# A change to a kernel

A Trainium2 kernel in Tile for eight cores. Each change is traced through the code before it is run; then its result is given, and at the end why.

## The inputs

From the reference program:

~~~python
D_MODEL = 1024
BATCH = 1
SEQ = 1024
DEPTH = 2
HEAD_DIM = 64
GRID_W = 64
RMS_EPS = 1e-6
NEG = -1e30
A_HEADS = 8
B_HEADS = 8
DILATED_BRANCHES = ((128, 1), (512, 4), (2048, 16))
WIN_BLOCK = 128
NA_ROWS = 8
NA_COLS = 16
C_HEADS = 16
Q_LORA = 384
KV_LORA = 128
QK_NOPE = 64
QK_ROPE = 32
V_DIM = 64
ROPE_THETA = 10000.0
Q_BLOCK = 128
T5_BUCKETS = 32
T5_MAX_DIST = 1024
T5_HEADS = max(A_HEADS, C_HEADS)
D_FF = -(-8 * D_MODEL // (3 * 256)) * 256
N_EVEN = (DEPTH + 1) // 2
N_ODD = DEPTH // 2
kernel_name = "hybrid_dilated_natten_mla_encoder"
_drawn_inputs = setup_float32
def setup_float32(seed: int = 0) -> dict:
    key = jax.random.key(0)
    ks = jax.random.split(key, 20)
    f32 = jnp.float32
    def w(k, shape, fan_in):
        return jax.random.normal(k, shape, f32) * (fan_in ** -0.5)
    def gain(k, shape):
        return 1.0 + 0.01 * jax.random.normal(k, shape, f32)
    mix_a_b = (A_HEADS + B_HEADS) * HEAD_DIM
    return {
        "x": jax.random.normal(ks[0], (BATCH, SEQ, D_MODEL), f32),
        "t5_table": 0.1 * jax.random.normal(ks[1], (T5_BUCKETS, T5_HEADS), f32),
        "attn_norm": gain(ks[2], (DEPTH, D_MODEL)),
        "ffn_norm": gain(ks[3], (DEPTH, D_MODEL)),
        "even_w_in": w(ks[4], (N_EVEN, D_MODEL, 3 * mix_a_b), D_MODEL),
        "na_rpb": 0.1 * jax.random.normal(ks[5], (N_EVEN, B_HEADS, 2 * NA_ROWS - 1, 2 * NA_COLS - 1), f32),
        "even_w_out": w(ks[6], (N_EVEN, mix_a_b, D_MODEL), mix_a_b),
        "odd_w_in": w(ks[7], (N_ODD, D_MODEL, Q_LORA + KV_LORA + QK_ROPE), D_MODEL),
        "mla_q_norm": gain(ks[8], (N_ODD, Q_LORA)),
        "mla_w_uq": w(ks[9], (N_ODD, Q_LORA, C_HEADS * (QK_NOPE + QK_ROPE)), Q_LORA),
        "mla_kv_norm": gain(ks[10], (N_ODD, KV_LORA)),
        "mla_w_uk": w(ks[11], (N_ODD, KV_LORA, C_HEADS * QK_NOPE), KV_LORA),
        "mla_w_uv": w(ks[12], (N_ODD, KV_LORA, C_HEADS * V_DIM), KV_LORA),
        "odd_w_out": w(ks[13], (N_ODD, C_HEADS * V_DIM, D_MODEL), C_HEADS * V_DIM),
        "ffn_w_gate": w(ks[14], (DEPTH, D_MODEL, D_FF), D_MODEL),
        "ffn_w_up": w(ks[15], (DEPTH, D_MODEL, D_FF), D_MODEL),
        "ffn_w_down": w(ks[16], (DEPTH, D_FF, D_MODEL), D_FF),
        "final_norm": gain(ks[17], (D_MODEL,)),
    }
def setup_float32(seed=0):
    import zlib
    import numpy as np
    out = dict(_drawn_inputs(seed))
    spreads = {}
    factors = {'t5_table': 4.676,
     'attn_norm': 8.0,
     'ffn_norm': 5.646,
     'na_rpb': 4.706,
     'mla_q_norm': 8.0,
     'mla_kv_norm': 8.0,
     'final_norm': 5.748}
    for name, (base, spread) in spreads.items():
        noise = np.random.default_rng([zlib.crc32(name.encode()), seed]).standard_normal(out[name].shape)
        drawn = base * np.exp(spread * noise) if base else spread * noise
        out[name] = __import__('jax').numpy.asarray(drawn.astype(out[name].dtype))
    for name, factor in factors.items():
        out[name] = (out[name] * factor).astype(out[name].dtype)
    return out
def setup_inputs():
    return {k: jnp.asarray(v).astype(jnp.bfloat16) for k, v in setup_float32(0).items()}
~~~

## The kernel

This version passes the check below. Parts that the changes do not touch are left out, as marked.

~~~python
import math
from contextlib import ExitStack
import numpy as np
import concourse.bass as bass
from concourse import mybir
from concourse.masks import make_identity
from concourse.replica_groups import get_cc_xor_peer_info
BF = mybir.dt.bfloat16
FH = mybir.dt.float16
F32 = mybir.dt.float32
FR = mybir.dt.float32r
ALU = mybir.AluOpType
ACTF = mybir.ActivationFunctionType
GROUPS = [list(range(8))]
BIG = 60000.0
EPS = 1e-6
S = 1024
R1, R2 = 5, 6
def input_shard_spec():
    ax = ("core_a", "core_b", "hbm")
    return {
        "na_rpb": (None, ax, None, None),
        "mla_w_uq": (None, None, ax),
        "mla_w_uk": (None, None, ax),
        "mla_w_uv": (None, None, ax),
    }
def _bucket(rel):
    n = np.abs(rel)
    nf = np.maximum(n, 8).astype(np.float32)
    large = 8 + (np.log(nf / np.float32(8)) / np.float32(math.log(128)) * 8).astype(np.int32)
    large = np.minimum(large, 15)
    return np.where(rel > 0, 16, 0) + np.where(n < 8, n, large)
def _consts():
    rel = np.arange(2048) - 1023
    bk = _bucket(rel)
    oh = np.zeros((34, 2048), np.float16)
    oh[bk, np.arange(2048)] = -1.0
    a = np.abs(rel)
    cnt = (a <= 64).astype(int) + ((a <= 256) & (rel % 4 == 0)) + (rel % 16 == 0)
    cadd = np.where(cnt > 0, -np.log(np.maximum(cnt, 1)), BIG).astype(np.float32)
    oh[32] = cadd
    oh[33] = cadd - oh[32].astype(np.float32)
    c = np.arange(64)
    c0 = np.clip(c - 8, 0, 48)
    ok = (c[None] >= c0[:, None]) & (c[None] < c0[:, None] + 16)
    cm = np.where(ok, 0.0, BIG).astype(np.float32)
    cm = np.ascontiguousarray(np.concatenate([cm, cm], 0)[::-1])
    pos = np.arange(S, dtype=np.float32)
    fr = (10000.0 ** (-np.arange(0, 32, 2, dtype=np.float32) / 32)).astype(np.float32)
    ang = pos[:, None] * fr[None]
    cos, sin = np.cos(ang).astype(np.float32), np.sin(ang).astype(np.float32)
    ktab = np.concatenate([cos, cos, -sin, sin], 1).astype(np.float32)
    sc = -(96.0**-0.5)
    qtab = (sc * np.concatenate([cos, cos, -sin, sin], 1).T).astype(np.float32)
    return oh, cm, np.ascontiguousarray(ktab), np.ascontiguousarray(qtab)
def kernel(tc, ins, outs):
    nc = tc.nc
# ... lines 58 to 62 left out
    f_d = nc.dram_tensor("f_scratch", [3, 2048], FH)
    r_d = nc.dram_tensor("r_scratch", [15, 192], FH)
    x_d = ins["x"][0]
    out = outs[0]
    pid = nc.sync.partition_id()
    PE = mybir.EngineType.PE
    DVE = mybir.EngineType.DVE
    ACT = mybir.EngineType.Activation
    POOL = mybir.EngineType.Pool
    with ExitStack() as es:
        cst = es.enter_context(tc.sbuf_pool(name="cst", bufs=1))
        ring1 = es.enter_context(tc.sbuf_pool(name="ring1", bufs=R1))
        wk = es.enter_context(tc.sbuf_pool(name="wk", bufs=1))
        ps = es.enter_context(tc.psum_pool(name="ps", bufs=1))
        ph0 = ExitStack()
        p0 = ph0.enter_context(tc.sbuf_pool(name="p0", bufs=1))
        rot = {"a": 0}
        def ps_a(name, shape=(128, 2, 512)):
            rot["a"] ^= 1
            return ps.tile(list(shape), F32, tag=f"a{1 - rot['a']}", bufs=1, name=name)
        def ps_o(shape, name):
            return ps.tile(shape, F32, tag="o", bufs=2, name=name)
        def ps_t(shape, dt, name):
            return ps.tile(shape, dt, tag="t", bufs=2, name=name)
        g0b = cst.tile([128, 8], BF, name="g0b")
        nc.sync.dma_start(out=g0b[:], in_=ins["attn_norm"][0].rearrange("(c p) -> p c", p=128))
        wv = ins["even_w_in"][0].rearrange("(c p) (i h d) -> p c i h d", p=128, i=6, h=8)
        wraw = p0.tile([128, 8, 6, 64], BF, name="wraw")
        xown = cst.tile([128, 1024], BF, name="xown")
        nc.sync.dma_start(out=xown[:], in_=x_d[bass.ds(pid * 128, 128), :])
        def load_w(i, after=None):
            d = nc.sync.dma_start(out=wraw[:, :, i, :], in_=wv[:, :, i, bass.ds(pid, 1), :].rearrange("p c h d -> p c (h d)"))
            if after is not None:
                hold(d, after)
        def hold(d, after):
            tc.add_manual_dep(d.ins, after.ins.name, mybir.DependencyInfo(mybir.DependencyClass.Sync, mybir.DependencyReason.DATA), reason="pace")
        tb = cst.tile([34, 3], BF, name="tb")
        nc.gpsimd.memset(tb[32:34, 0:1], 1.0)
        nc.gpsimd.memset(tb[32:34, 1:3], 0.0)
        load_w(0)
        load_w(1)
        nc.sync.dma_start(out=tb[0:32, 0:1], in_=ins["t5_table"][:, bass.ds(pid, 1)])
        nc.sync.dma_start(out=tb[0:32, 1:3], in_=ins["t5_table"][:, bass.ds(pid * 2, 2)])
        oh = p0.tile([34, 2048], FH, tag="a4", name="oh")
        nc.gpsimd.dma_start(out=oh[:], in_=oh_d[:, :])
        rpb = p0.tile([15, 31], BF, name="rpb")
        nc.sync.dma_start(out=rpb[:], in_=ins["na_rpb"][0, 0])
        cm = cst.tile([128, 64], F32, name="cm")
        nc.sync.dma_start(out=cm[:], in_=cm_d[:, :])
        wtile = cst.tile([128, 512], BF, name="wtile")
        nc.vector.memset(wtile[:], 1.0)
        def warm(n):
            t = ps_t([128, 512], F32, "warm")
            for _ in range(n):
                nc.tensor.matmul(t[:], wtile[:, 0:128], wtile[:], start=True, stop=True)
        identb = cst.tile([128, 128], BF, name="identb")
        identh = cst.tile([128, 128], FH, name="identh")
        make_identity(nc, identb[:])
        nc.gpsimd.tensor_copy(identh[:], identb[:])
        identr = cst.tile([128, 128], FH, name="identr")
        nc.gpsimd.memset(identr[:], 0.0)
        nc.gpsimd.affine_select(out=identr[:], in_=identr[:], compare_op=ALU.not_equal, fill=1.0, base=-127, pattern=[[1, 128]], channel_multiplier=1)
        nhalf = cst.tile([128, 8], F32, name="nhalf")
        nc.gpsimd.memset(nhalf[:], -0.5)
        g2 = cst.tile([128, 8, 2, 1], F32, name="g2")
        def prstd(dst, ms, add):
            t = wk.tile([128, 1], F32, tag="pw", bufs=3, name="pw")
            nc.gpsimd.tensor_scalar(t[:], ms, add, None, ALU.add)
            nc.gpsimd.tensor_tensor(dst, t[:], nhalf[:, 0:1], ALU.pow)
        sqj = wk.tile([128, 1024], BF, tag="sqj", name="sqj")
        ssq_own = cst.tile([128, 1], F32, name="ssq_own")
        GW = [512, 512, 512, 512, 512, 256]
        DR = [8, 8, 6]
        NRING = R1 + R2
        plan, W, ring = [], {}, {"issued": 0, "done": 0}
        ring2 = []
        ALLP = slice(0, 128)
        def pump(limit=99, after=None):
            n = 0
            while ring["issued"] < len(plan) and ring["issued"] - ring["done"] < NRING and n < limit:
                i = ring["issued"]
                if i % NRING >= R1 and not ring2:
                    return
                key, shape, parts = plan[i]
                if i % NRING < R1:
                    t = ring1.tile([128, 4096], BF, tag="w", name=f"w{i}")
                else:
                    t = ring2[-1].tile([128, 4096], BF, tag="w2", bufs=R2, name=f"w{i}")
                w = t[:, 0:shape[0] * shape[1]].rearrange("p (a b) -> p a b", a=shape[0])
                for pp_, src in parts:
                    d = nc.sync.dma_start(out=w[pp_], in_=src)
                    if after is not None:
                        tc.add_manual_dep(d.ins, after.ins.name, mybir.DependencyInfo(mybir.DependencyClass.Sync, mybir.DependencyReason.DATA), reason="pace")
                W[key] = w
                ring["issued"] += 1
                n += 1
        def pump_to(total):
            pump(max(0, total - ring["issued"]))
        for l in range(2):
# ... lines 162 to 171 left out
            wu = ins["ffn_w_up"][l].rearrange("(c p) f -> p c f", p=128)
            wd = ins["ffn_w_down"][l].rearrange("(f p) n -> p f n", p=128)
            o = 0
            for i, n in enumerate(GW):
                plan.append((("g", l, i), (8, n), [(ALLP, wg[:, :, o:o + n])]))
                plan.append((("u", l, i), (8, n), [(ALLP, wu[:, :, o:o + n])]))
                o += n
            for half in range(2):
                o = 0
                for i, n in enumerate(DR):
                    plan.append((("d", l, half, i), (n, 512), [(ALLP, wd[:, o:o + n, half * 512:half * 512 + 512])]))
                    o += n
        xT = p0.tile([128, 8, 8, 128], FR, name="xT")
        xTo = p0.tile([128, 8, 128], FR, name="xTo")
        xTb = xT[:].bitcast(BF)
        wqk = p0.tile([128, 2, 8, 128], FR, name="wqk")
        wvh = p0.tile([128, 8, 2, 64], FH, name="wvh")
        qk = [ps_a("qkA")]
        A, B = slice(0, 64), slice(64, 128)
        def fold(h, c):
            ks = slice(2 * c, 2 * c + 2)
            nc.vector.tensor_tensor(wqk[:, h, ks, :].rearrange("p k (i d) -> p k i d", i=2), wraw[:, ks, 3 * h:3 * h + 2, :], g2[:, ks].to_broadcast([128, 2, 2, 64]), ALU.mult)
        def qk_mm(h, hf, dst):
            for kc in range(8):
                nc.tensor.matmul(dst, wqk[:, h, kc, :], xT[:, hf * 4:hf * 4 + 4, kc, :], start=(kc == 0), stop=(kc == 7))
        f_sb = p0.tile([3, 2048], FH, tag="c4", name="f_sb")
        vs = cst.tile([128, 8, 2, 65], FH, tag="v", name="vs")
        nc.gpsimd.memset(vs[:, :, :, 64:65], 1.0)
        es.enter_context(tc.manual_schedule(engines={PE, DVE, ACT, POOL}))
        nc.vector.tensor_scalar(g2[:, :, 0, 0], g0b[:], -0.125, None, ALU.mult)
        nc.vector.tensor_copy(g2[:, :, 1, 0], g0b[:])
        warm(11)
        strips = [cst.tile([128, 1920], FH, name=f"strip{i}") for i in range(3)]
        def bias_mm(i):
            fp = ps_o([128, 512], "fp")
            nc.tensor.matmul(fp[0:3, :], tb[:], oh[:, i * 512:(i + 1) * 512], start=True, stop=True)
            nc.scalar.copy(f_sb[:, i * 512:(i + 1) * 512], fp[0:3, :])
        rst_all = cst.tile([128, 8, 1], F32, name="rst_all")
        rst_own = cst.tile([128, 1], F32, name="rst_own")
        for half in range(2):
            tp = ps_t([128, 4, 128], BF, "tp")
            for c in range(4):
                kc = half * 4 + c
                nc.tensor.transpose(tp[:, c, :], xown[:, kc * 128:kc * 128 + 128], identb[:])
            if half == 0:
                nc.vector.tensor_copy(xTo[:, 0:4, :], tp[:])
            else:
                gate = nc.scalar.copy(xTo[:, 4:8, :], tp[:])
        nc.scalar.activation(sqj[:], xown[:], ACTF.Square, scale=1.0 / 32.0, accum_out=ssq_own[:])
        for i in (2, 5, 3, 4):
            load_w(i, gate)
        for c in range(4):
            fold(0, c)
        with tc.collective(replica_groups=GROUPS, shared_outs=[xT[:], rst_all[:]], sems=2) as cc:
            inc0 = cc.remote_dma_broadcast_einops(xT[:], xTo[:], remote_sem=cc.sems[0], repeat="R p c f -> S p R c f")
            prstd(rst_own[:], ssq_own[:], EPS)
            inc1 = cc.remote_dma_broadcast_einops(rst_all[:], rst_own[:], remote_sem=cc.sems[1], repeat="R p f -> S p R f")
            cc.wait_inc(cc.sems[0], inc0, acquire=[xT[:]])
            cc.wait_inc(cc.sems[1], inc1, acquire=[rst_all[:]])
        for i in range(4):
            bias_mm(i)
        nc.sync.dma_start(out=f_d[:, :], in_=f_sb[:])
        nc.sync.dma_start(out=strips[0][:], in_=bass.AP(f_d, 0, [[1, 128], [1, 1920]]))
        warm(4)
        rsp = cst.tile([128, 2, 8], BF, name="rsp")
        nc.gpsimd.tensor_copy(rsp[:, 0, :], rst_all[:, :, 0])
        nc.gpsimd.tensor_tensor(rsp[:, 1, :], rst_all[:, :, 0], rsp[:, 0, :], ALU.subtract)
        rstb = p0.tile([128, 1024], F32, name="rstb")
        qk_mm(0, 0, qk[0][:, 0, :])
        for i in range(2):
            bp = ps_o([128, 512], "bp")
            for j in range(4):
                for e in range(2):
                    nc.tensor.matmul(bp[:, j * 128:(j + 1) * 128], rsp[:, e, i * 4 + j:i * 4 + j + 1].to_broadcast([128, 128]), identb[:], start=(e == 0), stop=(e == 1))
            nc.scalar.copy(rstb[:, i * 512:(i + 1) * 512], bp[:])
        qk_mm(0, 1, qk[0][:, 1, :])
        for j in range(4):
            fold(1, j)
        rp = p0.tile([15, 192], FH, name="rp")
        nc.gpsimd.memset(rp[:], 0.0)
        nc.gpsimd.tensor_scalar(rp[:, 80:111], rpb[:], -1.0, None, ALU.mult)
        nc.sync.dma_start(out=r_d[:, :], in_=rp[:])
        sb_ = cst.tile([128, 16, 64], FH, name="sb_")
        nc.gpsimd.memset(sb_[64:128, 15, :], BIG)
        nc.gpsimd.memset(sb_[0:64, 0, :], BIG)
        rsrc = bass.AP(r_d, 32, [[1, 64], [192, 15], [1, 64]])
        nc.sync.dma_start(out=sb_[64:128, 0:15, :], in_=rsrc)
        nc.sync.dma_start(out=sb_[0:64, 1:16, :], in_=rsrc)
        sbi = cst.tile([128, 10, 64], FH, name="sbi")
        def strip_b():
            nc.gpsimd.tensor_tensor(sb_[0:64, 1:16], sb_[0:64, 1:16], cm[0:64, None, :].to_broadcast([64, 15, 64]), ALU.add)
            nc.gpsimd.tensor_tensor(sb_[64:128, 0:15], sb_[64:128, 0:15], cm[64:128, None, :].to_broadcast([64, 15, 64]), ALU.add)
            nc.gpsimd.tensor_copy(sbi[:], sb_[:, 3:13, :])
            nc.gpsimd.memset(sbi[64:128, 8, :], BIG)
            nc.gpsimd.memset(sbi[0:64, 0, :], BIG)
            nc.gpsimd.memset(sbi[:, 9, :], BIG)
        def rev(ap):
            n = ap.shape[1] // 128
            return bass.AP(ap.tensor, ap.offset + 127, [list(ap.ap[0]), [128, n], [-1, 128]])
        qst = [cst.tile([128, 1024], BF, tag=f"q{h}", name=f"qst{h}") for h in range(2)]
        khs = [cst.tile([128, 1024], BF, tag=f"k{h}", name=f"khs{h}") for h in range(2)]
        kls = [cst.tile([128, 1024], BF, tag=f"kl{h}", name=f"kls{h}") for h in range(2)]
        def t128(ap):
            return ap.rearrange("p (a b) -> p a b", b=128)
        qkf = {}
        def split_a(h, hf, src):
            cs = slice(hf * 512, hf * 512 + 512)
            f = qkf[h, hf] = p0.tile([128, 512], F32, name=f"qkf{h}{hf}")
            nc.vector.tensor_tensor(f[:], src, rstb[:, cs], ALU.mult)
            nc.scalar.copy(khs[h][B, cs], f[B])
            nc.scalar.copy(rev(qst[h][A, cs]), t128(f[A]))
        def split_k(eng, h, hf):
            cs = slice(hf * 512, hf * 512 + 512)
            nc.gpsimd.tensor_copy(khs[h][A, cs], khs[h][B, cs])
            eng.tensor_tensor(kls[h][B, cs], qkf[h, hf][B], khs[h][B, cs], ALU.subtract)
            nc.gpsimd.tensor_copy(kls[h][A, cs], kls[h][B, cs])
        def split_q(eng, h, hf):
            cs = slice(hf * 512, hf * 512 + 512)
            eng.tensor_tensor(rev(qst[h][B, cs]), t128(qkf[h, hf][A]), rev(qst[h][A, cs]), ALU.subtract)
        def v_proj(i):
            vp = ps_o([128, 4, 2, 64], "vp")
            for j in range(4):
                r = i * 4 + j
                for kc in range(8):
                    nc.tensor.matmul(vp[:, j], xTb[:, r, kc, 1::2], wvh[:, kc, :, :], start=(kc == 0), stop=(kc == 7))
            for j in range(4):
                r = i * 4 + j
                nc.scalar.activation(vs[:, r, :, 0:64], vp[:, j], ACTF.Copy, scale=rst_all[:, r, :])
        split_a(0, 0, qk[0][:, 0, :])
        split_k(nc.vector, 0, 0)
        split_q(nc.vector, 0, 0)
        split_a(0, 1, qk[0][:, 1, :])
        split_k(nc.vector, 0, 1)
        nc.gpsimd.tensor_tensor(wvh[:], wraw[:, :, 2::3, :], g2[:, :, 1:2].to_broadcast([128, 8, 2, 64]), ALU.mult)
        qkb = [ps_t([128, 512], F32, f"qkb{i}") for i in range(2)]
        qk_mm(1, 0, qkb[0][:])
        for i in (1, 2):
            nc.sync.dma_start(out=strips[i][:], in_=bass.AP(f_d, i * 2048, [[1, 128], [1, 1920]]))
        def mid0(i):
            if i == 0:
                qk_mm(1, 1, qkb[1][:])
                strip_b()
            elif i < 3:
                v_proj(i - 1)
        def end0(i):
            if i < 2:
                split_a(1, i, qkb[i][:])
                split_k(nc.gpsimd, 1, i)
            elif i == 2:
                split_q(nc.vector, 0, 1)
                split_q(nc.gpsimd, 1, 0)
                split_q(nc.gpsimd, 1, 1)
            elif i == 6:
                open_p1()
        gains = {}
        def load_gain(key, ap):
            g = cst.tile([128, 1024], BF, name=f"gain_{key}")
            nc.sync.dma_start(out=g[:], in_=ap.rearrange("(o n) -> o n", o=1).to_broadcast([128, 1024]))
            gains[key] = g
        gq = cst.tile([128, 4], BF, name="gq")
        kt = cst.tile([128, 64], F32, name="kt")
        L1 = {}
        def open_p1():
            ph0.close()
            p1 = es.enter_context(tc.sbuf_pool(name="p1", bufs=1, reuse_waits="tile"))
            ring2.append(p1)
            L1["w1"] = p1.tile([128, 8, 544], BF, name="w1")
            L1["wuq"] = p1.tile([128, 3, 2, 128], BF, name="wuq")
            L1["wuk"] = p1.tile([128, 128], BF, name="wuk")
            L1["wuv"] = p1.tile([128, 128], BF, name="wuv")
            L1["qt"] = p1.tile([128, 1024], F32, name="qt")
            L1["GK"] = p1.tile([128, 8, 2, 128], FH, name="GK")
            L1["GQ"] = p1.tile([128, 8, 3, 128], FH, name="GQ")
            pump_to(8)
            nc.gpsimd.memset(L1["qt"][0:64, :], -(96.0 ** -0.5))
        def load_l1():
            nc.sync.dma_start(out=L1["w1"][:], in_=ins["odd_w_in"][0].rearrange("(c p) n -> p c n", p=128))
            uqv = ins["mla_w_uq"][0].rearrange("(c p) (h n) -> p c h n", p=128, h=2)
            for c in range(3):
                nc.sync.dma_start(out=L1["wuq"][:, c, :, 0:96], in_=uqv[:, c])
                nc.sync.dma_start(out=L1["wuq"][:, c, :, 96:112], in_=uqv[:, c, :, 80:96])
                nc.sync.dma_start(out=L1["wuq"][:, c, :, 112:128], in_=uqv[:, c, :, 64:80])
            nc.sync.dma_start(out=L1["wuk"][:], in_=ins["mla_w_uk"][0])
            nc.sync.dma_start(out=L1["wuv"][:], in_=ins["mla_w_uv"][0])
            nc.sync.dma_start(out=gq[:, 0:3], in_=ins["mla_q_norm"][0].rearrange("(c p) -> p c", p=128))
            nc.sync.dma_start(out=gq[:, 3:4], in_=ins["mla_kv_norm"][0].rearrange("(c p) -> p c", p=128))
            nc.sync.dma_start(out=kt[:], in_=ktab_d[bass.ds(pid * 128, 128), :])
            nc.sync.dma_start(out=L1["qt"][64:128, :], in_=qtab_d[:, :])
            load_gain("a1", ins["attn_norm"][1])
        load_gain("f0", ins["ffn_norm"][0])
        pump()
        def attention(ot, units, mid=None, end=None):
            oall = {}
            def stage1(u):
                w = u["w"]
                sp = ps.tile([128, 2, 512], F32, tag=u["slot"], bufs=1, name="s")
                spf = sp[:].rearrange("p a b -> p (a b)")
                u["scores"](spf)
                sb = wk.tile([128, 1024], F32, tag="sbs", bufs=3, name="sbs")
                nm = wk.tile([128, 1], F32, tag="nm", bufs=4, name="nm")
                nc.vector.tensor_tensor_reduce(sb[:, 0:w], spf[:, 0:w], u["strip"], 1.0, 3.0e38, ALU.add, ALU.min, nm[:])
                u["sb"], u["nm"] = sb, nm
            def stage1b(u):
                w = u["w"]
                p = wk.tile([128, 1024], FH, tag="p", bufs=3, name="p")
                nc.scalar.activation(p[:, 0:w], u["sb"][:, 0:w], ACTF.Exp, bias=u["nm"][:], scale=-1.0)
                u["p"] = p
            def stage2(u):
                nk = u["w"] // 128
                pt = ps_t([128, 8, 128], FH, "pt")
                for c in range(nk):
                    nc.tensor.transpose(pt[:, c, :], u["p"][:, c * 128:(c + 1) * 128], identh[:])
                pts = wk.tile([128, 8, 128], FH, tag="pts", bufs=3, name="pts")
                if u["evac"] == "v":
                    nc.vector.tensor_copy(pts[:, 0:nk, :], pt[:, 0:nk, :])
                else:
                    nc.scalar.copy(pts[:, 0:nk, :], pt[:, 0:nk, :])
                u["pts"] = pts
            def stage3(u):
                nk = u["w"] // 128
                t, h = u["t"], u["h"]
                if t not in oall:
                    oall[t] = wk.tile([128, 2, 64], FH, tag="oall", bufs=9, name="oall")
                op = ps_o([128, 65], "op")
                for c in range(nk):
                    nc.tensor.matmul(op[:], u["pts"][:, c, :], u["v"](c), start=(c == 0), stop=(c == nk - 1))
                rd = wk.tile([128, 1], F32, tag="rd", bufs=4, name="rd")
                nc.vector.reciprocal(rd[:], op[:, 64:65])
                if u["norm"] == "a":
                    nc.scalar.activation(oall[t][:, h, :], op[:, 0:64], ACTF.Copy, scale=rd[:])
                else:
                    nc.vector.tensor_scalar(oall[t][:, h, :], op[:, 0:64], rd[:], None, ALU.mult)
            def stage4(u):
                if u["h"] == 1:
                    tq = ps_o([128, 128], "tq")
                    nc.tensor.matmul(tq[:], oall[u["t"]][:].rearrange("p a d -> p (a d)"), identr[:], start=True, stop=True)
                    nc.scalar.copy(ot[:, u["t"], :], tq[:])
            n = len(units)
            for i in range(n + 4):
# ... lines 411 to 424 left out
        def exchange(ot, got):
            with tc.collective(replica_groups=GROUPS, shared_outs=[got[:]], sems=1) as cc:
                inc = cc.remote_dma_broadcast_einops(got[:], ot[:], remote_sem=cc.sems[0], rearrange="R p S f -> S p R f")
                cc.wait_inc(cc.sems[0], inc, acquire=[got[:]])
        NB = [(0, 512, 7), (0, 512, 5)] + [(128 * t - 256, 640, None) for t in range(2, 6)] + [(512, 512, 3), (512, 512, 1)]
        def units0(t):
            qs = slice(t * 128, (t + 1) * 128)
            def mk(h, k0, w, strip, evac):
                def scores(sp):
                    for a0 in range(0, w, 512):
                        n = min(512, w - a0)
                        nc.tensor.matmul(sp[:, a0:a0 + n], qst[h][:, qs], khs[h][:, k0 + a0:k0 + a0 + n], start=True, stop=False)
                        nc.tensor.matmul(sp[:, a0:a0 + n], qst[h][:, qs], kls[h][:, k0 + a0:k0 + a0 + n], start=False, stop=True)
                return dict(t=t, h=h, w=w, scores=scores, strip=strip, norm="av"[h], v=lambda c: vs[:, k0 // 128 + c, h, :], evac=evac)
            off = 896 - 128 * t
            k0, w, jr = NB[t]
            sB = sbi[:].rearrange("p a b -> p (a b)") if jr is None else sb_[:, jr:jr + 8, :].rearrange("p a b -> p (a b)")
            return mk(0, 0, 1024, strips[0][:, off:off + 1024], "vvavvavv"[t]), mk(1, k0, w, sB, "va"[t % 2])
        ot0 = cst.tile([128, 8, 128], FH, tag="ot", name="ot0")
        un = [units0(t) for t in range(8)]
        order0 = [un[t][h] for h in range(2) for t in range(8)]
        for i, u in enumerate(order0):
            u["slot"] = f"a{i % 2}"
        attention(ot0, order0, mid0, end0)
        got0 = cst.tile([128, 8, 128], FH, tag="got", name="got0")
        warm(5)
        exchange(ot0, got0)
        PIECES = [(0, 512), (512, 384), (896, 128)]
        def residual(dst, psum, resid, gain, i, st):
            o, n = PIECES[i]
            cs = slice(o, o + n)
            nc.vector.tensor_tensor(dst[:, cs], psum, resid[:, cs], ALU.add)
            j = wk.tile([128, 512], BF, tag="sqj", name="sqj2")
            nc.scalar.activation(j[:, 0:n], dst[:, cs], ACTF.Square, scale=1.0 / 32.0, accum_out=st["ssq"][:, i:i + 1])
            nc.vector.tensor_tensor(st["xg"][:, cs], dst[:, cs], gain[:, cs], ALU.mult)
            if i == 1:
                nc.vector.tensor_scalar(st["ssq"][:, 3:4], st["ssq"][:, 0:1], st["ssq"][:, 1:2], EPS, ALU.add, ALU.add)
        def norm_state():
            xg = wk.tile([128, 1024], F32, tag="sbs", bufs=3, name="xg")
            ssq = wk.tile([128, 4], F32, tag="ssq", bufs=2, name="ssq")
            return dict(xg=xg, ssq=ssq)
        def out_proj(got, l, resid, gain, name):
            x1 = cst.tile([128, 1024], F32, tag="xres", bufs=2, name=name)
# ... lines 468 to 479 left out
        def norm_rows(st, dst):
            r = wk.tile([128, 1], F32, tag="nr", bufs=2, name="nr")
            prstd(r[:], st["ssq"][:, 2:3], st["ssq"][:, 3:4])
            nc.vector.tensor_scalar(dst[:, 0:640], st["xg"][:, 0:640], r[:], None, ALU.mult)
            nc.scalar.activation(dst[:, 640:1024], st["xg"][:, 640:1024], ACTF.Copy, scale=r[:])
        def transpose_rows(h, name):
            hT = wk.tile([128, 8, 128], FH, tag="hT", name=name)
            for half in range(2):
                tp = ps_t([128, 4, 128], FH, "htp")
                for c in range(4):
                    cc_ = half * 4 + c
                    nc.tensor.transpose(tp[:, c, :], h[:, cc_ * 128:(cc_ + 1) * 128], identh[:])
                if half == 0:
                    nc.vector.tensor_copy(hT[:, 0:4, :], tp[:])
                else:
                    nc.scalar.copy(hT[:, 4:8, :], tp[:])
            return hT
        fin = {}
        def ffn(x1, st1, l, name, pump_ok, next_gain):
            h = wk.tile([128, 1024], FH, tag="h", name="hff")
            norm_rows(st1, h)
            hT = transpose_rows(h, "hTf")
            aT = wk.tile([128, 22, 128], FH, tag="aT", name="aT")
            f0 = 0
            for gi, n in enumerate(GW):
# ... lines 505 to 511 left out
                sg = wk.tile([128, 4, 128], F32, tag="sbs", bufs=3, name="sg")
# ... lines 513 to 517 left out
            if l == 1:
                for nm_, n in (("N", 3), ("F", 4)):
                    fin[nm_] = ring1.tile([128, n, 1024], BF, tag="w", name=f"fin{nm_}")
                    nc.gpsimd.memset(fin[nm_][:], 0.0)
            x2 = cst.tile([128, 1024], F32, tag="xres", bufs=2, name=name)
# ... lines 523 to 540 left out
        h = wk.tile([128, 1024], FH, tag="h", name="h1")
# ... lines 542 to 544 left out
        dmy = wk.tile([128, 1], F32, name="dmy")
# ... lines 546 to 553 left out
        ssc = wk.tile([128, 2], F32, name="ssc")
        sq3 = wk.tile([128, 512], BF, tag="sqj", name="sqj3")
        nc.scalar.activation(sq3[:, 384:512], pB[:, 0:128], ACTF.Square, scale=128.0 ** -0.5, accum_out=ssc[:, 1:2])
        rc = wk.tile([128, 2], F32, name="rc")
        prstd(rc[:, 1:2], ssc[:, 1:2], EPS)
        cn = wk.tile([128, 640], FH, name="cn")
        nc.gpsimd.memset(cn[:, 512:576], 0.0)
        ka = wk.tile([128, 64], F32, name="ka")
# ... lines 562 to 569 left out
        G = wk.tile([128, 5, 128], FH, name="G")
        nc.gpsimd.memset(G[:, 4, :], 0.0)
        tp = ps_t([128, 5, 128], FH, "ctp")
# ... lines 573 to 577 left out
        for c in range(3):
            nc.tensor.transpose(tp[:, c, :], cn[:, c * 128:(c + 1) * 128], identh[:])
        nc.vector.tensor_tensor(G[:, 0:3, :], tp[:, 0:3, :], gq[:, 0:3, None].to_broadcast([128, 3, 128]), ALU.mult)
        warm(8)
        GK, GQ = L1["GK"], L1["GQ"]
        v1 = cst.tile([128, 8, 2, 65], FH, tag="v", name="v1")
        nc.gpsimd.memset(v1[:, :, :, 64:65], 1.0)
        with tc.collective(replica_groups=GROUPS, shared_outs=[GK[:], GQ[:]], sems=2) as cc:
            inc0 = cc.remote_dma_broadcast_einops(GK[:], G[:, 3:5, :], remote_sem=cc.sems[0], repeat="R p c f -> S p R c f")
            inc1 = cc.remote_dma_broadcast_einops(GQ[:], G[:, 0:3, :], remote_sem=cc.sems[1], repeat="R p c f -> S p R c f")
            cc.wait_inc(cc.sems[0], inc0, acquire=[GK[:]])
            cc.wait_inc(cc.sems[1], inc1, acquire=[GQ[:]])
        qT = [cst.tile([128, 1024], FH, tag=f"q{h}", name=f"qT{h}") for h in range(2)]
        kT = [cst.tile([128, 1024], FH, tag=f"k{h}", name=f"kT{h}") for h in range(2)]
        for hf in range(2):
            cs = slice(hf * 512, hf * 512 + 512)
            rs = slice(hf * 4, hf * 4 + 4)
            kp = ps_a("kp", (128, 4, 128))
            nc.tensor.matmul(kp[:], L1["wuk"][:], GK[:, rs, 0, :], start=True, stop=True)
            kpf = kp[:].rearrange("p a b -> p (a b)")
            nc.scalar.copy(kT[0][0:64, cs], kpf[0:64])
            nc.vector.tensor_copy(kT[1][0:64, cs], kpf[64:128])
            nc.gpsimd.tensor_copy(kT[0][64:128, cs], GK[64:128, rs, 1, :])
            nc.gpsimd.tensor_copy(kT[1][64:128, cs], GK[64:128, rs, 1, :])
        def v_mm(i):
            vp = ps_o([128, 4, 2, 64], "vp1")
            for j in range(4):
                nc.tensor.matmul(vp[:, j], GK[:, i * 4 + j, 0, :], L1["wuv"][:], start=True, stop=True)
            nc.scalar.copy(v1[:, i * 4:i * 4 + 4, :, 0:64], vp[:])
        def q_mm(hh, hf, slot):
            cs = slice(hf * 512, hf * 512 + 512)
            rs = slice(hf * 4, hf * 4 + 4)
            qp = ps.tile([128, 4, 128], F32, tag=slot, bufs=1 if slot[0] == "a" else 2, name="qp")
            for c in range(3):
                mm = nc.tensor.matmul(qp[:], L1["wuq"][:, c, hh, :], GQ[:, rs, c, :], start=(c == 0), stop=(c == 2))
            nc.vector.tensor_tensor(rev(qT[hh][:, cs]), qp[:], L1["qt"][:, cs].rearrange("p (a b) -> p a b", b=128), ALU.mult)
            return mm
# ... lines 615 to 618 left out
        pump(after=first)
        load_gain("f1", ins["ffn_norm"][1])
        load_gain("fin", ins["final_norm"])
        def hook1(i):
            if i == 3:
                q_mm(0, 1, "t")
            elif i == 4:
                q_mm(1, 1, "t")
        def mk1(t, h, evac):
            qs = slice(t * 128, (t + 1) * 128)
            off = 896 - 128 * t
            def scores(sp):
                for hf in range(2):
                    cs = slice(hf * 512, hf * 512 + 512)
                    nc.tensor.matmul(sp[:, cs], qT[h][:, qs], kT[h][:, cs], start=True, stop=True)
            return dict(t=t, h=h, w=1024, scores=scores, strip=strips[1 + h][:, off:off + 1024], v=lambda c: v1[:, c, h, :], evac=evac, norm="av"[h], slot=f"a{h}")
        ot1 = cst.tile([128, 8, 128], FH, tag="ot", name="ot1")
# ... lines 636 to 640 left out
        got1 = cst.tile([128, 8, 128], FH, tag="got", name="got1")
# ... lines 642 to 646 left out
        ob = wk.tile([128, 1024], BF, tag="h", name="ob")
# ... lines 648 to 651 left out
        def route(base, r):
            return get_cc_xor_peer_info(base + r, r)
        with tc.collective(replica_groups=GROUPS, shared_outs=[finN[:], finF[:]], sems=2) as cc:
            for arm in tc.SwitchCoreId([mybir.EngineType.Pool], n=128):
                rank = arm.logical % 8
                base = arm.logical - rank
                if rank == 0:
                    cc.wait_entry_barrier(synchronizes=[])
                    for i, (buf, rs) in enumerate(((finN, range(1, 4)), (finF, range(4, 8)))):
                        n = sum(bin(route(base, r).peer_dma_mask).count("1") for r in rs)
                        cc.wait_inc(cc.sems[i], n, acquire=[buf[:]])
                else:
                    to = route(base, rank)
# ... lines 665 to 669 left out
~~~

## The check

Each version is built for the chip and then run in the instruction-level simulator with its race detector on. The run must end, and the outputs must be finite and agree with the reference within bounds. A version can fail by a data race, a semaphore race, a deadlock, NaN or inf, wrong values, a read of memory that it has not written, or a refusal by the build. The simulator fills memory that was never written with NaN and refuses most reads of bytes that still belong to an earlier tile. Tile gives a tile its slot at its first write; tiles of one tag take their slots in the order in which the code first writes them, while other ready work may be reordered; a deadlock over slots is found when the kernel is built.

## Change 1, to the kernel above

~~~diff
--- before.py
+++ after.py
@@ -44,7 +44,7 @@
     c0 = np.clip(c - 8, 0, 48)
     ok = (c[None] >= c0[:, None]) & (c[None] < c0[:, None] + 16)
     cm = np.where(ok, 0.0, BIG).astype(np.float32)
-    cm = np.ascontiguousarray(np.concatenate([cm, cm], 0)[::-1])
+    cm = np.ascontiguousarray(np.concatenate([cm, cm], 0)[::-1].astype(np.float16))
     pos = np.arange(S, dtype=np.float32)
     fr = (10000.0 ** (-np.arange(0, 32, 2, dtype=np.float32) / 32)).astype(np.float32)
     ang = pos[:, None] * fr[None]
@@ -99,15 +99,24 @@
         tb = cst.tile([34, 3], BF, name="tb")
         nc.gpsimd.memset(tb[32:34, 0:1], 1.0)
         nc.gpsimd.memset(tb[32:34, 1:3], 0.0)
+        rpb = p0.tile([15, 31], BF, name="rpb")
+        nc.sync.dma_start(out=rpb[:], in_=ins["na_rpb"][0, 0])
+        nc.sync.dma_start(out=tb[0:32, 0:1], in_=ins["t5_table"][:, bass.ds(pid, 1)])
+        nc.sync.dma_start(out=tb[0:32, 1:3], in_=ins["t5_table"][:, bass.ds(pid * 2, 2)])
+        xch = [p0.tile([128, 2, 1024], BF, name=f"xch{c}") for c in range(4)]
+        def load_x(c, after=None):
+            d = nc.sync.dma_start(out=xch[c][:], in_=x_d[c * 256:(c + 1) * 256, :].rearrange("(j p) d -> p j d", p=128))
+            if after is not None:
+                hold(d, after)
         load_w(0)
         load_w(1)
-        nc.sync.dma_start(out=tb[0:32, 0:1], in_=ins["t5_table"][:, bass.ds(pid, 1)])
-        nc.sync.dma_start(out=tb[0:32, 1:3], in_=ins["t5_table"][:, bass.ds(pid * 2, 2)])
-        oh = p0.tile([34, 2048], FH, tag="a4", name="oh")
+        load_x(0)
+        load_w(3)
+        load_w(4)
+        load_x(1)
+        oh = wk.tile([34, 2048], FH, tag="sbs", bufs=3, name="oh")
         nc.gpsimd.dma_start(out=oh[:], in_=oh_d[:, :])
-        rpb = p0.tile([15, 31], BF, name="rpb")
-        nc.sync.dma_start(out=rpb[:], in_=ins["na_rpb"][0, 0])
-        cm = cst.tile([128, 64], F32, name="cm")
+        cm = cst.tile([128, 64], FH, name="cm")
         nc.sync.dma_start(out=cm[:], in_=cm_d[:, :])
         wtile = cst.tile([128, 512], BF, name="wtile")
         nc.vector.memset(wtile[:], 1.0)
@@ -181,20 +190,14 @@
                 for i, n in enumerate(DR):
                     plan.append((("d", l, half, i), (n, 512), [(ALLP, wd[:, o:o + n, half * 512:half * 512 + 512])]))
                     o += n
-        xT = p0.tile([128, 8, 8, 128], FR, name="xT")
-        xTo = p0.tile([128, 8, 128], FR, name="xTo")
+        xT = p0.tile([128, 8, 1024], FR, name="xT")
         xTb = xT[:].bitcast(BF)
         wqk = p0.tile([128, 2, 8, 128], FR, name="wqk")
         wvh = p0.tile([128, 8, 2, 64], FH, name="wvh")
-        qk = [ps_a("qkA")]
         A, B = slice(0, 64), slice(64, 128)
-        def fold(h, c):
-            ks = slice(2 * c, 2 * c + 2)
-            nc.vector.tensor_tensor(wqk[:, h, ks, :].rearrange("p k (i d) -> p k i d", i=2), wraw[:, ks, 3 * h:3 * h + 2, :], g2[:, ks].to_broadcast([128, 2, 2, 64]), ALU.mult)
-        def qk_mm(h, hf, dst):
-            for kc in range(8):
-                nc.tensor.matmul(dst, wqk[:, h, kc, :], xT[:, hf * 4:hf * 4 + 4, kc, :], start=(kc == 0), stop=(kc == 7))
-        f_sb = p0.tile([3, 2048], FH, tag="c4", name="f_sb")
+        def fold(eng, h):
+            eng.tensor_tensor(wqk[:, h].rearrange("p k (i d) -> p k i d", i=2), wraw[:, :, 3 * h:3 * h + 2, :], g2[:].to_broadcast([128, 8, 2, 64]), ALU.mult)
+        f_sb = wk.tile([3, 2048], FH, tag="sbs", bufs=3, name="f_sb")
         vs = cst.tile([128, 8, 2, 65], FH, tag="v", name="vs")
         nc.gpsimd.memset(vs[:, :, :, 64:65], 1.0)
         es.enter_context(tc.manual_schedule(engines={PE, DVE, ACT, POOL}))
@@ -208,45 +211,6 @@
             nc.scalar.copy(f_sb[:, i * 512:(i + 1) * 512], fp[0:3, :])
         rst_all = cst.tile([128, 8, 1], F32, name="rst_all")
         rst_own = cst.tile([128, 1], F32, name="rst_own")
-        for half in range(2):
-            tp = ps_t([128, 4, 128], BF, "tp")
-            for c in range(4):
-                kc = half * 4 + c
-                nc.tensor.transpose(tp[:, c, :], xown[:, kc * 128:kc * 128 + 128], identb[:])
-            if half == 0:
-                nc.vector.tensor_copy(xTo[:, 0:4, :], tp[:])
-            else:
-                gate = nc.scalar.copy(xTo[:, 4:8, :], tp[:])
-        nc.scalar.activation(sqj[:], xown[:], ACTF.Square, scale=1.0 / 32.0, accum_out=ssq_own[:])
-        for i in (2, 5, 3, 4):
-            load_w(i, gate)
-        for c in range(4):
-            fold(0, c)
-        with tc.collective(replica_groups=GROUPS, shared_outs=[xT[:], rst_all[:]], sems=2) as cc:
-            inc0 = cc.remote_dma_broadcast_einops(xT[:], xTo[:], remote_sem=cc.sems[0], repeat="R p c f -> S p R c f")
-            prstd(rst_own[:], ssq_own[:], EPS)
-            inc1 = cc.remote_dma_broadcast_einops(rst_all[:], rst_own[:], remote_sem=cc.sems[1], repeat="R p f -> S p R f")
-            cc.wait_inc(cc.sems[0], inc0, acquire=[xT[:]])
-            cc.wait_inc(cc.sems[1], inc1, acquire=[rst_all[:]])
-        for i in range(4):
-            bias_mm(i)
-        nc.sync.dma_start(out=f_d[:, :], in_=f_sb[:])
-        nc.sync.dma_start(out=strips[0][:], in_=bass.AP(f_d, 0, [[1, 128], [1, 1920]]))
-        warm(4)
-        rsp = cst.tile([128, 2, 8], BF, name="rsp")
-        nc.gpsimd.tensor_copy(rsp[:, 0, :], rst_all[:, :, 0])
-        nc.gpsimd.tensor_tensor(rsp[:, 1, :], rst_all[:, :, 0], rsp[:, 0, :], ALU.subtract)
-        rstb = p0.tile([128, 1024], F32, name="rstb")
-        qk_mm(0, 0, qk[0][:, 0, :])
-        for i in range(2):
-            bp = ps_o([128, 512], "bp")
-            for j in range(4):
-                for e in range(2):
-                    nc.tensor.matmul(bp[:, j * 128:(j + 1) * 128], rsp[:, e, i * 4 + j:i * 4 + j + 1].to_broadcast([128, 128]), identb[:], start=(e == 0), stop=(e == 1))
-            nc.scalar.copy(rstb[:, i * 512:(i + 1) * 512], bp[:])
-        qk_mm(0, 1, qk[0][:, 1, :])
-        for j in range(4):
-            fold(1, j)
         rp = p0.tile([15, 192], FH, name="rp")
         nc.gpsimd.memset(rp[:], 0.0)
         nc.gpsimd.tensor_scalar(rp[:, 80:111], rpb[:], -1.0, None, ALU.mult)
@@ -257,71 +221,116 @@
         rsrc = bass.AP(r_d, 32, [[1, 64], [192, 15], [1, 64]])
         nc.sync.dma_start(out=sb_[64:128, 0:15, :], in_=rsrc)
         nc.sync.dma_start(out=sb_[0:64, 1:16, :], in_=rsrc)
+        gate = nc.scalar.activation(sqj[:], xown[:], ACTF.Square, scale=1.0 / 32.0, accum_out=ssq_own[:])
+        prstd(rst_own[:], ssq_own[:], EPS)
+        with tc.collective(replica_groups=GROUPS, shared_outs=[rst_all[:]], sems=1) as cc:
+            inc = cc.remote_dma_broadcast_einops(rst_all[:], rst_own[:], remote_sem=cc.sems[0], repeat="R p f -> S p R f")
+            cc.wait_inc(cc.sems[0], inc, acquire=[rst_all[:]])
+        load_x(2, gate)
+        load_x(3, gate)
+        load_w(2, gate)
+        load_w(5, gate)
         sbi = cst.tile([128, 10, 64], FH, name="sbi")
         def strip_b():
-            nc.gpsimd.tensor_tensor(sb_[0:64, 1:16], sb_[0:64, 1:16], cm[0:64, None, :].to_broadcast([64, 15, 64]), ALU.add)
-            nc.gpsimd.tensor_tensor(sb_[64:128, 0:15], sb_[64:128, 0:15], cm[64:128, None, :].to_broadcast([64, 15, 64]), ALU.add)
-            nc.gpsimd.tensor_copy(sbi[:], sb_[:, 3:13, :])
-            nc.gpsimd.memset(sbi[64:128, 8, :], BIG)
-            nc.gpsimd.memset(sbi[0:64, 0, :], BIG)
-            nc.gpsimd.memset(sbi[:, 9, :], BIG)
+            nc.vector.tensor_tensor(sb_[0:64, 1:16], sb_[0:64, 1:16], cm[0:64, None, :].to_broadcast([64, 15, 64]), ALU.add)
+            nc.vector.tensor_tensor(sb_[64:128, 0:15], sb_[64:128, 0:15], cm[64:128, None, :].to_broadcast([64, 15, 64]), ALU.add)
+            nc.vector.tensor_copy(sbi[:], sb_[:, 3:13, :])
+            nc.vector.memset(sbi[64:128, 8, :], BIG)
+            nc.vector.memset(sbi[0:64, 0, :], BIG)
+            nc.vector.memset(sbi[:, 9, :], BIG)
         def rev(ap):
             n = ap.shape[1] // 128
             return bass.AP(ap.tensor, ap.offset + 127, [list(ap.ap[0]), [128, n], [-1, 128]])
-        qst = [cst.tile([128, 1024], BF, tag=f"q{h}", name=f"qst{h}") for h in range(2)]
-        khs = [cst.tile([128, 1024], BF, tag=f"k{h}", name=f"khs{h}") for h in range(2)]
-        kls = [cst.tile([128, 1024], BF, tag=f"kl{h}", name=f"kls{h}") for h in range(2)]
-        def t128(ap):
-            return ap.rearrange("p (a b) -> p a b", b=128)
-        qkf = {}
-        def split_a(h, hf, src):
-            cs = slice(hf * 512, hf * 512 + 512)
-            f = qkf[h, hf] = p0.tile([128, 512], F32, name=f"qkf{h}{hf}")
-            nc.vector.tensor_tensor(f[:], src, rstb[:, cs], ALU.mult)
-            nc.scalar.copy(khs[h][B, cs], f[B])
-            nc.scalar.copy(rev(qst[h][A, cs]), t128(f[A]))
-        def split_k(eng, h, hf):
-            cs = slice(hf * 512, hf * 512 + 512)
-            nc.gpsimd.tensor_copy(khs[h][A, cs], khs[h][B, cs])
-            eng.tensor_tensor(kls[h][B, cs], qkf[h, hf][B], khs[h][B, cs], ALU.subtract)
-            nc.gpsimd.tensor_copy(kls[h][A, cs], kls[h][B, cs])
-        def split_q(eng, h, hf):
-            cs = slice(hf * 512, hf * 512 + 512)
-            eng.tensor_tensor(rev(qst[h][B, cs]), t128(qkf[h, hf][A]), rev(qst[h][A, cs]), ALU.subtract)
-        def v_proj(i):
-            vp = ps_o([128, 4, 2, 64], "vp")
-            for j in range(4):
-                r = i * 4 + j
+        qst_ = cst.tile([128, 2, 1024], BF, tag="q", name="qst")
+        khs_ = cst.tile([128, 2, 1024], BF, tag="k", name="khs")
+        kls_ = cst.tile([128, 2, 1024], BF, name="kls")
+        qst, khs, kls = [qst_[:, h, :] for h in range(2)], [khs_[:, h, :] for h in range(2)], [kls_[:, h, :] for h in range(2)]
+        rstb = p0.tile([128, 1024], F32, name="rstb")
+        def rev2(ap):
+            return bass.AP(ap.tensor, ap.offset + 127, [list(ap.ap[0]), list(ap.ap[1]), [128, 2], [-1, 128]])
+        def xpose(c):
+            for g in range(2):
+                tp = ps_t([128, 4, 256], BF, "tp")
+                for k in range(4):
+                    for j in range(2):
+                        nc.tensor.transpose(tp[:, k, j * 128:(j + 1) * 128], xch[c][:, j, (4 * g + k) * 128:(4 * g + k + 1) * 128], identb[:])
+                dst = xT[:, 4 * g:4 * g + 4, c * 256:(c + 1) * 256]
+                if g == 0:
+                    nc.scalar.copy(dst, tp[:])
+                else:
+                    nc.vector.tensor_copy(dst, tp[:])
+        qkp = {}
+        def qk_mm(c, h):
+            if c not in qkp:
+                qkp[c] = ps_o([128, 2, 256], "qkp")
+            for kc in range(8):
+                nc.tensor.matmul(qkp[c][:, h, :], wqk[:, h, kc, :], xT[:, kc, c * 256:(c + 1) * 256], start=(kc == 0), stop=(kc == 7))
+        def v_mm0(c):
+            vp = ps_o([128, 2, 2, 64], "vp")
+            for j in range(2):
+                r = 2 * c + j
                 for kc in range(8):
-                    nc.tensor.matmul(vp[:, j], xTb[:, r, kc, 1::2], wvh[:, kc, :, :], start=(kc == 0), stop=(kc == 7))
-            for j in range(4):
-                r = i * 4 + j
-                nc.scalar.activation(vs[:, r, :, 0:64], vp[:, j], ACTF.Copy, scale=rst_all[:, r, :])
-        split_a(0, 0, qk[0][:, 0, :])
-        split_k(nc.vector, 0, 0)
-        split_q(nc.vector, 0, 0)
-        split_a(0, 1, qk[0][:, 1, :])
-        split_k(nc.vector, 0, 1)
+                    nc.tensor.matmul(vp[:, j], xTb[:, kc, r * 256 + 1:(r + 1) * 256:2], wvh[:, kc, :, :], start=(kc == 0), stop=(kc == 7))
+            nc.vector.tensor_tensor(vs[:, 2 * c:2 * c + 2, :, 0:64], vp[:], rst_all[:, 2 * c:2 * c + 2, :].unsqueeze(3).to_broadcast([128, 2, 2, 64]), ALU.mult)
+        def split(c):
+            cs = slice(c * 256, (c + 1) * 256)
+            f = p0.tile([128, 2, 256], F32, tag="qkf", bufs=2, name="qkf")
+            nc.vector.tensor_tensor(f[:], qkp[c][:], rstb[:, None, cs].to_broadcast([128, 2, 256]), ALU.mult)
+            nc.scalar.copy(khs_[B, :, cs], f[B])
+            nc.gpsimd.tensor_copy(khs_[A, :, cs], khs_[B, :, cs])
+            fq = f[A].rearrange("p h (t n) -> p h t n", n=128)
+            nc.scalar.copy(rev2(qst_[A, :, cs]), fq)
+            nc.vector.tensor_tensor(kls_[B, :, cs], f[B], khs_[B, :, cs], ALU.subtract)
+            nc.gpsimd.tensor_copy(kls_[A, :, cs], kls_[B, :, cs])
+            nc.gpsimd.tensor_tensor(rev2(qst_[B, :, cs]), fq, rev2(qst_[A, :, cs]), ALU.subtract)
+        rsp = cst.tile([128, 2, 8], BF, name="rsp")
+        def rst_rows():
+            nc.gpsimd.tensor_copy(rsp[:, 0, :], rst_all[:, :, 0])
+            nc.gpsimd.tensor_tensor(rsp[:, 1, :], rst_all[:, :, 0], rsp[:, 0, :], ALU.subtract)
+            for i in range(2):
+                bp = ps_o([128, 512], "bp")
+                for j in range(4):
+                    for e in range(2):
+                        nc.tensor.matmul(bp[:, j * 128:(j + 1) * 128], rsp[:, e, i * 4 + j:i * 4 + j + 1].to_broadcast([128, 128]), identb[:], start=(e == 0), stop=(e == 1))
+                nc.scalar.copy(rstb[:, i * 512:(i + 1) * 512], bp[:])
+        fold(nc.vector, 0)
+        xpose(0)
+        fold(nc.vector, 1)
+        bias_mm(0)
+        bias_mm(1)
+        bias_mm(2)
+        bias_mm(3)
+        nc.sync.dma_start(out=f_d[:, :], in_=f_sb[:])
+        for i in range(3):
+            nc.sync.dma_start(out=strips[i][:], in_=bass.AP(f_d, i * 2048, [[1, 128], [1, 1920]]))
+        rst_rows()
+        qk_mm(0, 0)
+        xpose(1)
+        qk_mm(0, 1)
+        split(0)
         nc.gpsimd.tensor_tensor(wvh[:], wraw[:, :, 2::3, :], g2[:, :, 1:2].to_broadcast([128, 8, 2, 64]), ALU.mult)
-        qkb = [ps_t([128, 512], F32, f"qkb{i}") for i in range(2)]
-        qk_mm(1, 0, qkb[0][:])
-        for i in (1, 2):
-            nc.sync.dma_start(out=strips[i][:], in_=bass.AP(f_d, i * 2048, [[1, 128], [1, 1920]]))
+        qk_mm(1, 0)
+        qk_mm(1, 1)
+        split(1)
+        xpose(2)
+        v_mm0(0)
+        strip_b()
+        v_mm0(1)
+        xpose(3)
         def mid0(i):
             if i == 0:
-                qk_mm(1, 1, qkb[1][:])
-                strip_b()
-            elif i < 3:
-                v_proj(i - 1)
+                qk_mm(2, 0)
+                qk_mm(2, 1)
+                split(2)
+            elif i == 1:
+                v_mm0(2)
+                qk_mm(3, 0)
+                qk_mm(3, 1)
+                split(3)
+            elif i == 2:
+                v_mm0(3)
         def end0(i):
-            if i < 2:
-                split_a(1, i, qkb[i][:])
-                split_k(nc.gpsimd, 1, i)
-            elif i == 2:
-                split_q(nc.vector, 0, 1)
-                split_q(nc.gpsimd, 1, 0)
-                split_q(nc.gpsimd, 1, 1)
-            elif i == 6:
+            if i == 4:
                 open_p1()
         gains = {}
         def load_gain(key, ap):
@@ -361,7 +370,7 @@
         load_gain("f0", ins["ffn_norm"][0])
         pump()
         def attention(ot, units, mid=None, end=None):
-            oall = {}
+            oall, done = {}, {}
             def stage1(u):
                 w = u["w"]
                 sp = ps.tile([128, 2, 512], F32, tag=u["slot"], bufs=1, name="s")
@@ -402,7 +411,8 @@
                 else:
                     nc.vector.tensor_scalar(oall[t][:, h, :], op[:, 0:64], rd[:], None, ALU.mult)
             def stage4(u):
-                if u["h"] == 1:
+                done[u["t"]] = done.get(u["t"], 0) + 1
+                if done[u["t"]] == 2:
                     tq = ps_o([128, 128], "tq")
                     nc.tensor.matmul(tq[:], oall[u["t"]][:].rearrange("p a d -> p (a d)"), identr[:], start=True, stop=True)
                     nc.scalar.copy(ot[:, u["t"], :], tq[:])
@@ -442,7 +452,7 @@
             return mk(0, 0, 1024, strips[0][:, off:off + 1024], "vvavvavv"[t]), mk(1, k0, w, sB, "va"[t % 2])
         ot0 = cst.tile([128, 8, 128], FH, tag="ot", name="ot0")
         un = [units0(t) for t in range(8)]
-        order0 = [un[t][h] for h in range(2) for t in range(8)]
+        order0 = [un[t][1] for t in range(4)] + [un[t][0] for t in range(8)] + [un[t][1] for t in range(4, 8)]
         for i, u in enumerate(order0):
             u["slot"] = f"a{i % 2}"
         attention(ot0, order0, mid0, end0)
@@ -587,8 +597,9 @@
             inc1 = cc.remote_dma_broadcast_einops(GQ[:], G[:, 0:3, :], remote_sem=cc.sems[1], repeat="R p c f -> S p R c f")
             cc.wait_inc(cc.sems[0], inc0, acquire=[GK[:]])
             cc.wait_inc(cc.sems[1], inc1, acquire=[GQ[:]])
-        qT = [cst.tile([128, 1024], FH, tag=f"q{h}", name=f"qT{h}") for h in range(2)]
-        kT = [cst.tile([128, 1024], FH, tag=f"k{h}", name=f"kT{h}") for h in range(2)]
+        qT_ = cst.tile([128, 2, 1024], FH, tag="q", name="qT")
+        kT_ = cst.tile([128, 2, 1024], FH, tag="k", name="kT")
+        qT, kT = [qT_[:, h, :] for h in range(2)], [kT_[:, h, :] for h in range(2)]
         for hf in range(2):
             cs = slice(hf * 512, hf * 512 + 512)
             rs = slice(hf * 4, hf * 4 + 4)
~~~

### Trace

1. The hunks in order.
 - `_consts`: `cm` becomes a float16 constant.
 - Loads: `rpb` and `tb` move earlier. Four `xch` tiles [128,2,1024] BF are added in `p0`. `load_w(3)` and `load_w(4)` lose their hold. `oh` moves to `wk` tag `sbs`; `cm` becomes FH.
 - Tiles: `xT` becomes [128,8,1024]. `xTo` and `qk` go, `fold` covers all 8 chunks, and `f_sb` moves to `sbs`.
 - The `xT` exchange, its transposes and the old `qk_mm` calls go.
 - A collective for `rst_all` alone is added, with one semaphore. `strip_b` moves from Pool to DVE. `qst_`, `khs_` and `kls_` become one tile each. `xpose`, `qk_mm`, `v_mm0`, `split`, `rst_rows`, `mid0` and `end0` are new or rewritten.
 - `stage4` counts units per `t`; `order0` changes; `qT_` and `kT_` become one tile each.

2. `cm` in fp16: the values are 0 and 60000. In fp16 the spacing near 60000 is 32, and 60000 = 1875·32, so it is exact. The line that creates `cm_d` is left out. `oh` is already a float16 constant loaded into an FH tile, so the printed lines show no conflict.

3. Space in `p0`: `xch` adds 4·4096 = 16384 bytes. Gone are `oh` 4096, `f_sb` 4096 and `xTo` 4096. `qkf` falls from 4·2048 to 2·2048, another 4096. The net is 0. In `cst`, `cm` shrinks by 128 bytes and the q/k/kl tiles keep their bytes. In `wk`, `sbs` slots are 4096 bytes, and [34,2048] FH takes exactly 4096.

4. Does sharing `sbs` lock up? First writes run `oh`, `f_sb`, then attention's `sb`. Unit 0 takes slot 3. Unit 1 needs `oh` free; its readers are the four `bias_mm` calls, emitted before attention. Unit 2 needs `f_sb` free; its last reader is `nc.sync.dma_start(out=f_d[:, :], in_=f_sb[:])`, also earlier. No later instruction is waited on.

5. Layout of `xT`. `x_d[c*256:(c+1)*256].rearrange("(j p) d -> p j d")` puts token c·256+j·128+p in `xch[c][p,j]`. The transpose of columns (4g+k)·128.. lands in `tp[:, k, j*128..]` and is copied to `xT[:, 4g+k, c*256..]`. For c=3, g=1, k=3, j=1: feature chunk 7, tokens 896..1023. The weights use "(c p)" rows, which match. `tp` is 4·256·2 = 2048 bytes, one bank, and every transpose writes aligned bf16 pairs.

6. `v_mm0`: `xTb` is [128,8,2048], and `r * 256 + 1:(r + 1) * 256:2` gives 128 high halves; r=7 gives 1793..2047. Since x is bf16, its high half is the whole value. `rst_all[:, 2*c:2*c+2, :]` is [128,2,1]; `unsqueeze(3)` makes [128,2,1,1], broadcast to [128,2,2,64]. `g2[:, :, 1:2]` is broadcast over two axes the same way. Only `vp` comes from PSUM, so the DVE operand rule holds.

7. Do the two groups sharing `qkp[c]` erase each other? h=0 occupies 1 KiB and h=1 the other. The Trainium skill's PSUM page says a first matmul clears the bank's written bits, not its data, so harm comes only to a group still open. h=0 runs kc 0..7 to `stop` before h=1 starts, even with `xpose(1)` between, which uses tag `t`. `vp[:, j]` groups are likewise sequential.

8. `rev2(qst_[A, :, cs])`: the AP is [p], [1024,2], [128,2], [-1,128], with offset +127. For c=1 it covers columns 256..511 of both heads, each block of 128 reversed, as `rev` did. `fq` has shape [64,2,2,128]. Three free dimensions reach Pool's `tensor_tensor`; the Trainium skill describes that layout as three 3-D patterns and counts partitions separately in the operand encoding. The DVE subtraction has both inputs at partition 64, one quadrant.

9. PSUM tag `o`, two slots, first writes: fp×4, bp×2, qkp0, qkp1, vp0, vp1, then in the loop qkp2, vp2, qkp3, vp3 with `op` and `tq`. Before qkp0, the copy of bp0 is emitted; qkp1 needs bp1, copied in `rst_rows`; vp0 needs qkp0, read by `split(0)`; vp1 needs qkp1, read by `split(1)`. On the four in-order engines every wait points backwards. Tag `t` behaves alike: each `tp` is copied before the next `g` is emitted. `qkf` in `split(2)` waits for the readers of `split(0)`, also backwards.

10. Removing `qk = [ps_a("qkA")]` flips `rot`, so later `ps_a` tiles swap a0 and a1. Consecutive tiles still alternate, and `kp` is copied out before its tag recurs. The `ps_a` user in ffn is left out; the printed lines give no cycle.

11. The removed collective also waited for `xT`. Now every core loads x itself, and ordinary tile dependencies order `xch` → `tp` → `xT`. The remaining collective sends `rst_own` after `prstd` wrote it, with `cc.wait_inc(cc.sems[0], inc, acquire=[rst_all[:]])` before any reader. Nothing that Pool issues later is needed for that wait. `gate` needs only `xown`, so the held loads of `xch` 2, 3 and segments 2, 5 cannot circle back. `fold(1)` reads segments 3:5, loaded by `load_w(3)` and `load_w(4)`.

12. Are keys present for the new order? Before the loop, splits 0 and 1 fill tokens 0..511 and `v_mm0` blocks 0..3. Unit 0 (head B, t=0) and unit 1 (t=1) use keys 0..511. Unit 2 (t=2) uses 0..639, which needs `split(2)`, emitted in `mid0(0)`; unit 3 uses 128..767. Unit 4 is head A with all 1024 keys, after `split(3)` in `mid0(1)` and `v_mm0(3)` in `mid0(2)`. The loop body is left out; `range(n + 4)` fits stage 1 of unit i at trip i with later stages lagging, not leading. With that, even stage 1 placed before `mid(i)` leaves one trip of margin.

13. `strip_b` runs before attention, so units 0..3 see finished `sb_` and `sbi`. The in-place adds are fp16 over identical ranges, and both inputs share start partitions 0 or 64.

14. `stage4`: t=0..3 get head B first, then head A; the second visit makes `done` 2, and both halves of `oall[t]` are written. t=4..7 get A, then B. Eight `oall` tiles fit 9 buffers. In layer 1 each t also has two units, so the order of the left-out list does not matter.

15. `open_p1` at trip 4 closes `p0`. The last `p0` uses are `split(3)` at trip 1 and `v_mm0(3)` at trip 2; the memset of `qt` on Pool comes after `split(3)`'s Pool work. `reuse_waits="tile"` covers the overlap.

16. `qT_` and `kT_` take the single `q` and `k` slots once layer 0's score matmuls end, all earlier in the program. `qT[hh][:, cs]` still has 512 columns and a partition pair, which is all `rev` uses. `vs[..., 64:65]` is still memset before use.

17. Weighing: no fault found. The riskiest new access is unit 2's read of `khs_` and `kls_` columns 512..639, closed by `split(2)` in `mid0(0)`. Residual doubt lies in the left-out loop body and the `cm_d` declaration. The forecast is a pass.

Verdict before the run: it passes the check (chance of passing: 82 in 100).

### Result

The version passed the check.

## Why change 1 passed

A near version read memory that it had not written, or went out of bounds:

~~~text
concourse.bass_interp.WorkerFailure: Worker process crashed during simulation: 1 (exit code 1), 2 (exit code 1), 3 (exit code 1), 4 (exit code 1), 5 (exit code 1), 6 (exit code 1), 7 (exit code 1), 8 (exit code 1)
Worker 1 raised RuntimeError: Attempt to read data for sbuf tensor oall_577 (id: 71) accessed memory that's partially uninitialized
(The other workers' errors are in this exception's `raised`, and on stderr.)
~~~

From that version to this one:

~~~diff
--- before.py
+++ after.py
@@ -371,5 +371,5 @@
         pump()
         def attention(ot, units, mid=None, end=None):
-            oall = {}
+            oall, done = {}, {}
             def stage1(u):
                 w = u["w"]
@@ -412,5 +412,6 @@
                     nc.vector.tensor_scalar(oall[t][:, h, :], op[:, 0:64], rd[:], None, ALU.mult)
             def stage4(u):
-                if u["h"] == 1:
+                done[u["t"]] = done.get(u["t"], 0) + 1
+                if done[u["t"]] == 2:
                     tq = ps_o([128, 128], "tq")
                     nc.tensor.matmul(tq[:], oall[u["t"]][:].rearrange("p a d -> p (a d)"), identr[:], start=True, stop=True)
~~~

The change reorders layer 0's units with `order0 = [un[t][1] for t in range(4)] + [un[t][0] for t in range(8)] + [un[t][1] for t in range(4, 8)]`. For t = 0 to 3, head 1 now runs before head 0. `stage4` transposes the whole of `oall[u["t"]]`, both heads, so it must wait for the second unit of its t, whichever head that is. The lines that hold this are `done[u["t"]] = done.get(u["t"], 0) + 1` and `if done[u["t"]] == 2:`.

The near version kept `if u["h"] == 1:`. At unit 0 (t = 0, head 1) stage 3 had written only `oall[t][:, 1, :]`; the matmul then read all 128 columns, 64 of them unwritten. The message says so: `oall_577` is "partially uninitialized". The rule, that never-written bytes may as a rule not be read, is the check's own. In the earlier kernel all head 0 units came first, so `h == 1` did mean the second visit.

The keys also hold: unit 2 needs columns up to 639, and `split(2)` is emitted in `mid0(0)`.

On a chip. No chip run of this version is shown, and a pass in the simulator leaves that open.

The trace in hindsight. The forecast was right. Step 14 decided it: it found that the count makes the second visit trigger the transpose, for both unit orders. Step 17 named a different access as the riskiest, the key columns of unit 2; the near version's run shows that the `oall` read was the one that broke.

Step 9 holds where the lines are printed: its order for tag `o`, with vp2 before qkp3, is the order in which the code writes these tiles, and "vp0 needs qkp0" and the rest follow from the two slots. Where `op` and `tq` fall among them in the loop rests on left-out lines.

Steps 10 and 12 rested on left-out lines: the `ps_a` users and the loop body. Step 2's doubt about `cm_d` is settled as far as the check reaches.

To carry over. When attention units are reordered so that a tile's two halves are no longer written in a fixed order, check every trigger keyed on an index such as the head, and confirm that it still fires only after both halves are written.
